# A change to a kernel

A Trainium2 kernel in raw Bass. Each change is traced through the code before it is run; then its result is given, and at the end why.

## The inputs

From the reference program:

~~~python
D_MODEL = 2048
BATCH = 1
SEQ = 256
DEPTH = 1
GRID_W = 64
CTX_LEN = 256
MIX_W = D_MODEL
GDN_W = MIX_W // 2
HYENA_W = MIX_W - GDN_W
GDN_HEADS = 8
GDN_HEAD_DIM = GDN_W // GDN_HEADS
GDN_CONV = 5
GDN_CHUNK = 64
HYENA_CONV = 3
HYENA_EMB = 33
HYENA_FILTER_W = 64
HYENA_DECAY_TARGET = 1e-2
HYENA_FAST_PCT = 0.3
HYENA_SLOW_PCT = 1.5
D_FF = ((8 * D_MODEL // 3 + 255) // 256) * 256
EPS = 1e-6
COL_K = 0
COL_V = COL_K + GDN_W
COL_Q = COL_V + GDN_W
COL_BETA = COL_Q + GDN_W
COL_Z = COL_BETA + 4 * GDN_HEADS
COL_HY = COL_Z + GDN_W
IN_COLS = COL_HY + 3 * HYENA_W
kernel_name = "hybrid_gdn_hyena_prefix_dit_block"
~~~

The reference program's inputs, by name, type and shape:

~~~text
x: float32 [1, 256, 2048]
c: float32 [1, 2048]
ctx: float32 [1, 256, 2048]
c_ctx: float32 [2048]
w_mod: float32 [1, 2048, 12288]
b_mod: float32 [1, 12288]
norm_pre_mix: float32 [1, 2048]
norm_post_mix: float32 [1, 2048]
norm_pre_ffn: float32 [1, 2048]
norm_post_ffn: float32 [1, 2048]
w_in: float32 [1, 2048, 7200]
conv_qkv: float32 [1, 5, 3072]
a_log: float32 [1, 2, 8]
dt_bias: float32 [1, 2, 8]
gdn_norm: float32 [1, 128]
conv_hy: float32 [1, 3, 3072]
conv_hy_b: float32 [1, 3072]
filt_w1: float32 [1, 33, 64]
filt_b1: float32 [1, 64]
filt_freq1: float32 [1, 64]
filt_w2: float32 [1, 64, 64]
filt_b2: float32 [1, 64]
filt_freq2: float32 [1, 64]
filt_w3: float32 [1, 64, 64]
filt_b3: float32 [1, 64]
filt_freq3: float32 [1, 64]
filt_w4: float32 [1, 64, 2048]
hyena_bias: float32 [1, 1024]
w_out: float32 [1, 2048, 2048]
w_gate: float32 [1, 2048, 5632]
w_up: float32 [1, 2048, 5632]
w_down: float32 [1, 5632, 2048]
~~~

## The kernel

This version passes the check below. Parts that the changes do not touch are left out, as marked.

~~~python
from contextlib import ExitStack
import numpy as np
import concourse.bass as bass
from concourse import mybir
F32 = mybir.dt.float32
F32R = mybir.dt.float32r
BF16 = mybir.dt.bfloat16
I32 = mybir.dt.int32
ALU = mybir.AluOpType
ACT = mybir.ActivationFunctionType
P = 128
D = 2048
KT_N = D // P
SEQ = 256
# ... lines 15 to 66 left out
    def at(self, t):
        p = next(p for p in reversed(list(self.phases.values())) if t >= p.base)
        return p, (t - p.base) // p.n, (t - p.base) % p.n
# ... lines 70 to 84 left out
        before = sum(1 for t in range(p.base) if self.raw[t] == s)
# ... lines 86 to 103 left out
    C, S = np.cos(t * w), np.sin(t * w)
# ... lines 105 to 118 left out
def build(nc, A, out):
    ctx = ExitStack()
    with ctx:
        base0 = (nc.sbuf_base + 63) // 64 * 64
        KB = 1024
        def at(name, kb, shape, dt=F32):
            return nc.alloc_sbuf_tensor_at(name, shape, dt, offset=base0 + int(kb * KB))
# ... lines 126 to 137 left out
        tabs = at("tabs", 126, [P, 7, NCHUNK, 2 * HEADS])
        gt = at("g_tok", 123.25, [P, NCHUNK, 2 * HEADS])
        vec = at("vectors", 127.75, [P, 4, KT_N])
        modc = at("mod", 128, [P, 2, 96])
        bmod = at("bmod", 128.75, [P, 96])
        taps = at("taps", 129.125, [P, HEADS, 15])
        hytaps = at("hytaps", 129.625, [P, HEADS, 9])
        hybias = at("hy_biases", 129.90625, [P, HEADS, 3])
        small = at("small", 130, [P, 64])
        cvec = at("c_vec", 130.5, [P, 3, 2 * KT_N])
        hv = [at(f"head_vectors{u}", kb, [P, 7 * NCHUNK * 2]) for u, kb in enumerate((131, 205.0625))]
        gst = at("g_static", 131.25, [P, 2, 2, NCHUNK])
        gtr = at("g_tok_hi_lo", 123.5, [P, 2, NCHUNK, 2 * HEADS], F32R)
        ss = at("sumsq", 131.375, [P, 4, 6])
        ct = at("head_taps", 131.5, [P, 15])
        hct = at("hy_taps", 131.625, [P, 12])
        mct = at("middle_taps", 131.5625, [P, 3])
        hmct = at("hy_middle_taps", 131.6875, [P, 6])
        scal = at("scales", 131.75, [P, 2, 2, KT_N])
        mixf = at("mix_f32", 132, [P, HEADS, SEQ])
        x0 = at("hy_x0", 140, [P, HEADS, SEQ])
        silu = [at("k_silu", 140, [P, 2, SEQ]), at("v_silu", 142, [P, 2, SEQ]), at("q_silu", 144, [P, 1, SEQ])]
        th = at("conv_tanh", 145, [P, 2, SEQ])
        zbuf = at("z_raw", 147, [P, SEQ])
        utok = at("u_tok", 148, [P, 2, HY_CH])
        pre = at("pre_conv", 156, [P, 2, SEQ + 4])
        cx1 = at("hy_x1", 158.0625, [P, SEQ])
        cvh = at("hy_v", 159.0625, [P, SEQ])
        zs = at("z_silu", 160.0625, [P, SEQ])
        G0_ = 161.0625
        qT = at("q_T", G0_, [P, 2, P])
        bA, bM, bY, bDT, bD, bBeta = (at(n, G0_ + 1 + 2 * q, [P, NCHUNK, P])
                                      for q, n in enumerate(("A", "M", "YT", "DT", "D", "beta_rows")))
        ex = at("decay_kq", G0_ + 13, [P, 2, P])
        ktok, vtok, kT, qe = ([at(f"{n}{u}", G0_ + 14 + 8 * u + 2 * q, [P, NCHUNK, P]) for u in range(2)]
                              for q, n in enumerate(("k_tok", "v_tok", "k_T", "qe")))
        bZ = [at(f"Z{d}", G0_ + 30 + 2 * d, [P, NCHUNK, P]) for d in range(2)]
        att, bS, vt = ([at(f"{n}{d}", G0_ + 34 + 2 * q + d, [P, 2, P]) for d in range(2)] for q, n in enumerate(("attn", "S", "v_new")))
        vs = [at(f"v_scaled{d}", G0_ + 40 + 0.5 * d, [P, P]) for d in range(2)]
        oraw = at("o_raw", G0_ + 41, [P, 2, P])
        strict = at("strict_squares", 204.0625, [P, 2, P])
        trir = at("triangles", 205.75, [P, 2, P], F32R)
        bMr, bYr, bDTr, bDr = (at(n, G0_ + 1 + 2 * q, [P, NCHUNK, P], F32R)
                               for q, n in ((1, "g_f_hi"), (2, "g_b_lo"), (3, "g_f_lo"), (4, "g_b_hi")))
        rqe = at("q_scales", 205.3125, [P, 4])
        ssb = at("sumsq_o", 205.375, [P, 4, 2])
        xc = at("xc", 156, [P, KT_N, TOK])
        xsq = [at(f"x_sq{u}", kb, [P, 4, TOK]) for u, kb in enumerate((188, 148))]
        rr = at("rms", 192, [P, 3, TOK])
        rows = at("mod_rows", 198, [P, TOK])
        cpad = at("c_padded", 201.0625, [P, KT_N, 32])
        sel = at("row_select", 203.0625, [P, 2])
        mraw = [at(f"w_mod_raw{s}", kb, [P, TILE]) for s, kb in enumerate((88, 104, 96, 112, 64, 72, 140, 188, 24, 148))]
        mraw_h = [at(f"w_mod_raw_h{j}", kb, [P, TILE]) for j, kb in enumerate((164, 172, 180, 148))]
        MOD_SLOT = [0, 1, 2, 3, 4, 5, 6, 0, 1, 2, 3, 4, 5, 9, 6, 0, 4, 5, 6, 4, 5, 7, 8, 6, 4, 8, 6, 4, 8, 5, 4, 6]
        macc_h = at("w_mod_sum_h", 80, [P, 512])
        mpiece_h = [at(f"w_mod_piece_h{s}", 82 + 2 * s, [P, 512]) for s in range(3)]
        macc_o = at("w_mod_sum_o", 148, [P, 4, 512])
        mtile_o = [at(f"w_mod_tile_o{s}", 188 + 8 * s, [P, TILE]) for s in range(2)]
        macc_d = at("w_mod_sum_d", 22, [P, 512])
        mpiece_d = [at(f"w_mod_piece_d{s}", 24 + 2 * s, [P, 512]) for s in range(4)]
        gb = at("gate_rows", 158.0625, [P, 2, TOK])
        filt = at("filt", 8, [P, 2, 2 * HY_CH])
        dft_f = at("dft_front", 24, [P, 2, 2, SEQ])
        fm = at("filter_mlp", 28, [P, 4, SEQ])
        hb0 = at("hy_bias", 36, [1, HY_CH])
        fw = at("filter_w", 40, [P, 3 * FW + 2 * HY_CH])
        ab = at("taps_sum_diff", 48, [P, 2, 2, HY_CH])
        kri_f = [at(f"k_re_im_front{part}", kb, [P, 2, 4, SEQ]) for part, kb in enumerate((132, 148))]
        win = at("window", 80, [P, 2, HY_CH])
        wrates = at("window_rates", 32, [1, HY_CH])
        fv = at("filter_v", 207.0625, [FW, 8])
        kri = at("k_re_im", 32, [P, KT_N, TOK])[:, :, SEQ:]
        dft = at("dft", 80, [P, 4, 2, SEQ])
        pp = [[at(f"prod{part}{f}", kb, [P, HY_CH]) for f, kb in enumerate(kbs)]
              for part, kbs in enumerate(((162.0625, 166.0625), (170.0625, 179.0625)))]
        hyt = at("hy_products", 175.0625, [P, 2, 2, SEQ])
        mh = at("mix_hi", 0, [P, KT_N, SEQ], F32R)
        ml = at("mix_lo", 16, [P, KT_N, SEQ], F32R)
        xres = at("x_res", 32, [P, KT_N, SEQ])
# ... lines 218 to 223 stand in the diff
        h2h, h2l = h2[:, :, 0], h2[:, :, 1]
        fhi = at("ff_hi", 131.75, [P, FF_T, SEQ], F32R)
        flo = (at("ff_lo_a", 48, [P, 12, SEQ], F32R), at("ff_lo_b", 175.75, [P, 32, SEQ], F32R))
        fs = at("ff_silu", 60, [P, 2, SEQ])
        fa = at("ff_act", 62, [P, 2, SEQ])
        gs = at("ff_gate", 120, [P, 2, SEQ])
        uh = at("ff_up", 122, [P, 2, SEQ])
        scal2 = at("scales2", 131, [P, 3, KT_N])
        dn = at("down_out", 0, [P, 2, D])
        dsq = at("down_sq", 16, [P, 2, 512])
        r3 = at("rms3", 21, [P, 4, 2])
        dss = at("down_sumsq", 21.0625, [P, 4, 2])
        rdiag = at("rms_diagonal", 20, [P, 2, P])
        res = at("result", 48, [P, KT_N, SEQ])
        G = [ctx.enter_context(nc.psum_tensor(f"g{i}", [P, 512], F32)) for i in range(6)]
        O = [ctx.enter_context(nc.psum_tensor(f"o{i}", [P, 512], F32)) for i in range(2)]
        GA = Phase("gates", 1, 1, [2], [1])
        H0, Hf = Phase("head0", 3, 1, [2, 1, 0], [0, 3, 0]), Phase("heads_first", 6, 1, [1, 0] * 3, [1, 0] * 3)
        H = Phase("heads", 12, 3, [1, 0] * 6, [1, 0] * 6, joined=True)
        HT = Phase("heads_tail", 11, 1, [1, 0] * 5 + [1], [1, 0] * 5 + [1])
        W0, W = Phase("out0", 2, 1), Phase("out", 14, 1)
        Fa0 = Phase("ffa0", 4, 1, [2, 0, 1, 2], [0, 2, 1, 0])
        Fa, Fb = Phase("ffa", 4, 5, RAW_OF_4, [1, 0] * 2), Phase("ffb", 4, 16, RAW_OF_4, [1, 0] * 2)
        DN_TILES = FF_T // 4
        DN = Phase("down", 44, 1, split=[1, 0] * 22, loads=[2 if q in (2, 5, 8) else 1 for q in range(DN_TILES)] * 4)
        st = Stream([GA, H0, Hf, H, HT, W0, W, Fa0, Fa, Fb, DN])
        st.plan()
        N_CONST, N_HEAD_CONST = 2, 6
        in_order = lambda a, p, first: (A[a], [first + j for j in range(p.n)], p.n)
        of_heads = lambda h: [7 * (h + 1) + j for j in range(3)] + [7 * h + j for j in range(3, 6)]
        src = {"gates": in_order("w_gates_t", GA, 0), "head0": in_order("w_heads_t", H0, 0),
               "heads_first": (A["w_heads_t"], of_heads(0), 0), "heads": (A["w_heads_t"], of_heads(1) + of_heads(2), 14),
               "heads_tail": (A["w_heads_t"], [7 * HEADS - 4, 7 * HEADS - 3, 7 * HEADS - 2] + [7 * h + 6 for h in range(HEADS)], 0),
               "out0": in_order("w_out_t", W0, 0), "out": in_order("w_out_t", W, 2),
               "ffa0": in_order("w_ff_t", Fa0, 0), "ffa": in_order("w_ff_t", Fa, 4),
               "ffb": in_order("w_ff_t", Fb, 24)}
        DNK = 11
        kri_d = nc.dram_tensor("k_re_im_spilled", (P, KT_N, SEQ), F32, kind="Internal").ap()
        landed = [sem(f"raw_landed{s}") for s in range(RAW_SLOTS)]
        hi_ready, lo_ready, w_used = sem("w_hi_ready"), sem("w_lo_ready"), sem("w_tile_used")
        head_consts_in = sem("head_consts_in")
        c_in, consts_in, res_in, stored = sem("c_in"), sem("consts_in"), sem("res_in"), sem("stored")
        x_in = [sem(f"x_in{j}") for j in range(4)]
        cs_ready, cs_act, xsq_done, xsum_done, xn_done = sem("c_ready"), sem("c_act"), sem("x_squared"), sem("x_summed"), sem("x_normed")
        xsq_used, xsum_rows = sem("x_sq_used"), sem("x_sum_rows")
        mod_landed = [sem(f"mod_landed{s}") for s in range(len(mraw))]
        lev_in, rates_in, rates_pe, win_ready = sem("lev_in"), sem("window_rates_in"), sem("window_rates_spread"), sem("window_ready")
        mod_used, rows_out, rows_t, mod_cols = sem("mod_tile_used"), sem("mod_rows_out"), sem("mod_rows_t"), sem("mod_cols")
        mpiece_landed, mtile_landed, dpiece_landed = ([sem(f"mod_{n}_landed{s}") for s in range(c)]
                                                      for n, c in (("head", 3), ("out", 2), ("down", 4)))
        first_landed, first_used = [sem(f"mod_first_landed{j}") for j in range(4)], sem("mod_first_used")
        mtile_done, macc_used = sem("mod_late_piece_done"), sem("mod_sum_used")
        scal_ready, hx_ready, h_hi, h_lo = sem("scales_ready"), sem("h_ctx_scaled"), sem("h_hi_ready"), sem("h_lo_ready")
        gates_act, gates_dve, gates_t = sem("gates_act"), sem("gates_dve"), sem("gates_pe")
        evac, taps_done, tanh_st, silu_done = sem("head_tile_out"), sem("conv_taps_done"), sem("conv_tanh"), sem("silu_done")
        z_tanh, zs_done, uh_t, uh_out = sem("z_tanh"), sem("z_silu_done"), sem("uh_transposed"), sem("uh_out")
        inv_pe, inv_act, inv_dve = sem("inverse_pe"), sem("inverse_act"), sem("inverse_dve")
        beta_rows, att_done = sem("beta_rows"), sem("attention_done")
        scan_pe, scan_act, scan_dve = ([sem(f"scan_{n}_{m}") for m in "fb"] for n in ("pe", "act", "dve"))
        o_pe, o_act, o_dve = sem("o_pe"), sem("o_act"), sem("o_dve")
        filt_in, filt_in2, fl_pe, fl_act, fl_dve = (sem("filter_mlp_in"), sem("filter_in"), sem("filter_pe"), sem("filter_act"),
                                                    sem("filter_dve"))
        filt_zero = sem("filter_first_back_tap_zero")
        filt_pad, filt_in_w = sem("filter_rows_padded"), sem("filter_inner_weights_in")
        kri_out, kri_in, dft_in = sem("k_re_im_stored"), sem("k_re_im_back"), sem("dft_back")
        hy_u, hy_p, hy_b, hy_y = sem("hyena_transformed"), sem("hyena_products"), sem("hyena_back"), sem("hyena_out")
        y_hi, y_lo, mix_hi, mix_lo = sem("hyena_hi"), sem("hyena_lo"), sem("mix_hi_ready"), sem("mix_lo_ready")
        wo_free, wo_sq, wo_sum, post1 = sem("out_bank_free"), sem("out_sq"), sem("out_sq_used"), sem("res_done")
        r_ln, r_exp, r_done, h2_s = sem("rms2_log_ready"), sem("rms2_first_ready"), sem("rms2_ready"), sem("h2_scaled")
        s2_sq, s2_sum, h2_f, h2_hi, h2_lo = sem("res_sq"), sem("res_sq_used"), sem("h2_f32"), sem("h2_hi"), sem("h2_lo")
        ff_half, ff_gate = sem("ff_half_out"), sem("ff_gate_summed")
        ff_silu, ff_act, ff_hi, ff_lo = sem("ff_silu"), sem("ff_act"), sem("ff_hi"), sem("ff_lo")
        dn_free, dn_sq, dn_y, dn_r = sem("down_banks_free"), sem("down_sq"), sem("down_last_out"), sem("down_rms_ready")
        dn_t, fin = sem("down_turned"), sem("result_ready")
        LV = range(1, 7)
        STEPS = {"ip": ["tok", "dec", "dT", "kT", "qT", "kk", "u"] + [x for l in LV for x in (f"DN{l}", f"Y{l}", f"UT{l}") if x != "DN1"],
                 "ia": ["lf0", "lf1", "vt", "sq", "e1", "e2", "qn", "kT", "qT", "qe"] + [x for l in LV for x in (f"X{l}", f"Y{l}") if x != "X1"],
                 "iv": ["hv", "nr", "kt", "A", "U0", "D1", "ag"] + [x for l in LV for x in (f"M{l}", f"DT{l}", f"D{l}") if x != "D1"] + ["Z"],
                 "sp": ["z0", "s0", "k1", "z1", "s1", "k2", "z2", "s2", "k3", "z3"],
                 "sa": ["vs0", "vs1", "vs2", "vn2", "vn3"],
# ... lines 304 to 349 left out
        IDN, TRI, ONES = sq[:, 0], (sq[:, 1], sq[:, 2]), sq[:, 3]
# ... lines 351 to 409 left out
        def column_sums(pe, n, sums, bank, b0, b1):
            pe.wait_ge(mtile_done, n)
            for b in range(b0, b1):
                last = pe.matmul(bank[:, SEQ + b:SEQ + b + 1], sums[b // 4][:, b % 4 * P:(b % 4 + 1) * P], ONES[:, 0:1],
# ... lines 414 to 594 left out
        def gates_pe(pe, slot):
# ... lines 596 to 600 left out
            elif slot == 3:
# ... lines 602 to 604 left out
                pe.matmul(G[2][:, 0:64], ONES, gt[:, :, :], start=True, stop=True).then_inc(gates_t, 1)
# ... lines 606 to 665 left out
        def _(pe):
# ... lines 667 to 689 left out
                last.then_inc(rows_t, 1)
            def gates_part(k0, k1):
                if k0 == 0:
                    tile_ready(pe, GA, 0, 0)
                for k in range(k0, k1):
                    pe.wait_ge(h_lo, k + 1)
                    last = mm3(pe, G[2][:, :TOK], GA.split[0], k, hh[:, k, :], hl[:, k, :], k == 0, k == KT_N - 1)
                return last
            def squares(j):
                pe.wait_ge(xsq_done, j + 1)
                for kk in range(4):
                    last = pe.matmul(G[0][32 * kk:32 * kk + 32, :], ONES[:, 0:32], xsq[j % 2][:, kk], start=(j == 0), stop=(j == 3))
                last.then_inc(xsq_used, 1)
            def squares_sum():
                pe.wait_ge(xsum_rows, 1)
                pe.matmul(G[2][:, :], ONES, rr[:, 2], start=True, stop=True).then_inc(xsum_done, 1)
            def mlp(l):
                filter_mlp_pe(pe, l)
            def taps_(s0, s1):
                for s in range(s0, s1):
                    filter_taps_pe(pe, s)
            def spectrum(n):
                filter_dft_pe(pe, n // 2, n % 2)
            def first_chunk(j):
                pe.wait_ge(first_landed[j], 16)
                for kk in range(4):
                    last = pe.matmul(G[5][32 * kk:32 * kk + 32, :], cpad[:, 4 * j + kk], mraw_h[j][:, kk * 512:(kk + 1) * 512],
                                     start=(j == 0), stop=(j == 3))
                last.then_inc(first_used, 1)
            def spin(n):
                for _ in range(n):
                    pe.matmul(G[5][:, :], ONES, sqt[:, 0:4 * P], start=True, stop=True)
            def rates():
                pe.wait_ge(rates_in, 16)
                for n in range(2):
                    last = pe.matmul(G[1 + n][:, :], ONES[0:1, :], wrates[:, n * 512:(n + 1) * 512], start=True, stop=True)
                last.then_inc(rates_pe, 1)
            def spectra(n0, n1):
                for n in range(n0, n1):
                    spectrum(n)
            def k_part(k0, k1):
                head_piece(pe, H0, 0, 0, "k", k0, k1)
            def v_part(k0, k1):
                head_piece(pe, H0, 0, 1, "v", k0, k1)
            def q_part(k0, k1):
                head_piece(pe, H0, 0, 2, "q", k0, k1)
            pe.wait_ge(c_in, 32)
            rates()
            mlp(0)
            mlp(1)
            pe.wait_ge(cs_ready, 1)
            chunk(0, lambda: (squares(0), squares(1), mlp(2)), lambda: (squares(2), spin(2), taps_(0, 3)),
                  lambda: (squares(3), squares_sum(), taps_(3, 8)))
            chunk(1)
            chunk(2, lambda: spectra(0, 2), lambda: spectra(2, 3), lambda: spectra(3, 5), lambda: spectra(5, 7))
            chunk(3, lambda: spectra(7, 8), lambda: spectra(8, 10), lambda: spectra(10, 11), lambda: spectra(11, 13))
            chunk(4, lambda: spectra(13, 15), lambda: spectra(15, 16), lambda: gates_part(0, 2), lambda: gates_part(2, 4))
            chunk(5, lambda: k_part(0, 2), lambda: k_part(2, 4), lambda: gates_part(4, 6), lambda: gates_part(6, 8))
            chunk(6, lambda: k_part(4, 6), lambda: k_part(6, 8), lambda: gates_part(8, 10), lambda: gates_part(10, 12))
            chunk(7, lambda: k_part(8, 10), lambda: k_part(10, 12), lambda: v_part(0, 2))
            rows_to_columns(7)
            v_part(2, 8)
            gates_part(12, KT_N).then_inc(w_used, 1)
            k_part(12, KT_N)
            v_part(8, KT_N)
            first_chunk(0)
            gates_pe(pe, 1)
            q_part(0, 4)
            first_chunk(1)
            gates_pe(pe, 3)
            q_part(4, 8)
            first_chunk(2)
            q_part(8, 12)
            first_chunk(3)
            q_part(12, KT_N)
            head_pe(pe, Hf, 0, 0, 0, 0)
            for i in range(H.iters):
                head_pe(pe, H, i, 0, 2 * i + 1, 1)
                head_pe(pe, H, i, 6, 2 * i + 2, 0)
            tail_pe(pe)
# ... lines 770 to 788 stand in the diff
            column_sums(pe, HEAD_PIECES + 16, sums, G[2], 0, 8)
            keep_warm(18)
            column_sums(pe, HEAD_PIECES + 32, sums, G[2], 8, 16).then_inc(macc_used, 1)
            keep_warm(12)
            pe.wait_ge(post1, 1)
            keep_warm(4)
            for k in range(KT_N):
                pe.wait_ge(s2_sq, k // 4 + 1 if k < 12 else k - 8)
                pe.matmul(G[3][:, :SEQ], ONES, xsq2[:, k % 8], start=(k == 0), stop=(k == KT_N - 1)).then_inc(s2_sum, 1)
                if k in (3, 7):
                    keep_warm(3)
            keep_warm(8)
            pe.wait_ge(r_done, 2)
            keep_warm(6)
            def ff_tiles(p, i, m0, j0=0):
                for j in range(j0, 4):
                    tile_ready(pe, p, i, j)
                    b = (O[0], O[1], G[2], G[3])[j]
                    pe.wait_ge(ff_act, m0 + 2 * i + j // 2 + 1)
                    for k in range(KT_N):
                        last = mm_pair(pe, b, p.split[j], k, h2[:, k], h2h[:, k], k == 0, k == KT_N - 1)
                    last.then_inc(w_used, 1)
            tile_ready(pe, Fa0, 0, 1)
            pe.wait_ge(ff_act, 1)
            for k in range(KT_N):
                pe.wait_ge(h2_lo, k + 1)
                for j in range(2):
                    last = mm_pair(pe, O[j], Fa0.split[j], k, h2[:, k], h2h[:, k], k == 0, k == KT_N - 1)
                    if k == KT_N - 1:
                        last.then_inc(w_used, 1)
            ff_tiles(Fa0, 0, 0, 2)
            with pe.Fori(0, Fa.iters) as i:
                ff_tiles(Fa, i, 2)
            with pe.Fori(0, Fb.iters) as i:
                ff_tiles(Fb, i, 12)
            for i in range(DN.iters):
                for j in range(DN.n):
                    n, q = DN_GROUP(i, j)
                    tile_ready(pe, DN, i, j)
                    if q == 0 and n < 2:
                        pe.wait_ge(ff_act, FF_T + n + 1)
                    elif q == 0:
                        pe.wait_ge(dn_free, n - 1)
                    if n == 0 and q in (0, DN_TILES - 1):
                        pe.wait_ge(ff_lo, FF_T - 4 if q == 0 else FF_T)
                    for kk in range(4):
                        k = 4 * q + kk
                        lo = flo[0][:, k] if k < 12 else flo[1][:, k - 12]
                        for t in range(2):
                            rows_ = slice(t * P, (t + 1) * P)
                            last = mm_tokens(pe, DN_BANKS[n % 2][t], DN.split[j], kk, fhi[:, k, rows_], lo[:, rows_],
                                             k == 0, k == FF_T - 1)
                    last.then_inc(w_used, 1)
                    if q == DN_TILES - 2:
                        mod_column_sum(pe, HEAD_PIECES + 48 + 16 * n, [macc_d], G[4])
            pe.wait_ge(dn_r, 2)
            pe.wait_ge(dn_y, 2)
            for m, b in enumerate(TURN_BANKS):
                for k in (2 * m, 2 * m + 1):
                    for t in range(2):
                        last = pe.matmul(b[:, (k % 2) * SEQ + t * P:(k % 2) * SEQ + (t + 1) * P], dn[:, t, k * P:(k + 1) * P],
                                         rdiag[:, t], start=True, stop=True)
                last.then_inc(dn_t, 1)
        def inverse_act(act, h, u, step):
            if step[:2] == "lf":
                d = int(step[2])
                w_iv(act, h, "hv")
                w_ip(act, h - 1, "UT6")
                for part, g in enumerate(((bMr, bDTr), (bDr, bYr))[d]):
                    for c in range(NCHUNK):
                        last = act.activation(g[:, c], strict[:, d], ACT.Copy, scale=gst[:, part, d, c:c + 1])
            elif step == "be":
                w_iv(act, h - 1, "A")
                for c in range(NCHUNK):
                    last = act.activation(bBeta[:, c], TRI[1], ACT.Identity, scale=hvv[u][:, BETA_GAP, c, 0:1],
                                          bias=hvv[u][:, BETA, c, 1:2])
                last.then_inc(beta_rows, 1)
                return
            elif step == "vt":
                w_ip(act, h, "tok")
# ... lines 869 to 928 left out
        def _(act):
# ... lines 930 to 1151 left out
            def out_act(p, j, m):
                refill(act, split_hi, p, 0, j)
                act.copy(ot[:, m], O[j % 2][:, :SEQ])
                if m >= 2:
                    act.wait_ge(wo_sum, m - 1)
                act.activation(osq[:, j % 2], O[j % 2][:, :SEQ], ACT.Square).then_inc(wo_sq, 1)
# ... lines 1158 to 1163 left out
            def out_last(j):
                m = KT_N - 2 + j
                tile_done(act, W, 0, W.n - 2 + j)
                act.wait_ge(wo_sum, m - 1)
                act.activation(osq[:, j], O[j][:, :SEQ], ACT.Square).then_inc(wo_sq, 1)
                act.copy(ot[:, m], O[j][:, :SEQ])
                act.sem_inc(wo_free, 1)
                if j == 1:
                    root_guess(wo_sum, G[0])
                refill(act, split_hi, W, 0, W.n - 2 + j)
                if j == 1:
                    act.wait_ge(r_done, 1)
                    act.activation(r2[:, 2, 0:1], ONES[:, 0:1], ACT.Ln)
# ... lines 1177 to 1187 left out
            for j in range(W.n - 2):
                out_act(W, j, j + 2)
            act.activation(r2[:, 0, 0:1], ONES[:, 0:1], ACT.Ln)
# ... lines 1191 to 1206 left out
            act.activation(fs[:, 0, 0:1], ONES[:, 0:1], ACT.Silu)
# ... lines 1208 to 1240 left out
        mulv, addv, subv = ALU.mult, ALU.add, ALU.subtract
        def conv(e, dst, pre, taps_of, n):
            w = dst.shape[-1]
            for t in range(n):
                if t != n // 2:
                    if t:
                        e.drain()
                    last = e.scalar_tensor_tensor(out=dst, in0=pre[..., t:t + w], scalar=taps_of(t), in1=dst, op0=mulv, op1=addv)
            return last
        def mod_piece(v, k, raw_, acc):
            c = cvec[:, 2, 2 * k:2 * k + 1]
            if k:
                last = v.scalar_tensor_tensor(out=acc, in0=raw_, scalar=c, in1=acc, op0=mulv, op1=addv)
# ... lines 1254 to 1274 left out
        def modulation(v, n, chunks, count, bank):
            v.wait_ge(macc_used, count)
            w = 4 * chunks
            v.tensor_tensor(modc[:, 0, bass.ds(4 * n + 32, w)], bank[:, SEQ:SEQ + w], bmod[:, bass.ds(4 * n + 32, w)], addv)
        def inverse_dve(v, h, u, step):
# ... lines 1280 to 1286 left out
            elif step == "nr":
                w_ia(v, h, "sq")
                v.tensor_scalar(ss[:, 1], ss[:, 0], 0.25, EPS, mulv, addv)
# ... lines 1290 to 1343 left out
        def scan_dve_(v, h, u, step):
            if step == "nb":
                v.wait_ge(o_act, h + 1)
                v.tensor_scalar(ssb[:, 1, 0:2], ssb[:, 3, 0:2], 1.0 / HD, EPS, mulv, addv)
# ... lines 1348 to 1373 left out
            for d in BOTH:
                c = ORDER[d][n]
                if step[0] == "S":
# ... lines 1377 to 1379 left out
                    else:
                        last = v.scalar_tensor_tensor(out=bS[d][:, (n + 1) % 2], in0=bS[d][:, n % 2],
                                                      scalar=hvv[u][:, E_LAST, c, d:d + 1], in1=F[d][:, at_chunk(2)],
                                                      op0=mulv, op1=addv)
                else:
                    w_sp(v, d, h, f"k{n}")
                    last = v.scalar_tensor_tensor(out=vt[d][:, 0], in0=F[d][:, at_chunk(1)],
                                                  scalar=hvv[u][:, NEG_BETA_EG, c, d:d + 1], in1=vt[d][:, 0], op0=mulv, op1=addv)
                last.then_inc(scan_dve[d], 1)
        def filter_mlp_dve(v, l):
            v.wait_ge(fl_pe, l + 1)
            v.tensor_scalar(fm[0:FW, 1], G[3][0:FW, 0:SEQ], fv[:, 2 * l:2 * l + 1], fv[:, 2 * l + 1:2 * l + 2], addv, mulv)
            v.drain()
            v.tensor_scalar(fm[0:FW, 2], fm[0:FW, 1], 1 / (2 * np.pi), 12582912.0, mulv, addv)
            v.drain()
            v.tensor_scalar(fm[0:FW, 2], fm[0:FW, 2], 12582912.0, None, subv)
            for c in TWO_PI:
                v.drain()
                v.scalar_tensor_tensor(out=fm[0:FW, 1], in0=fm[0:FW, 2], scalar=-c, in1=fm[0:FW, 1], op0=mulv, op1=addv)
# ... lines 1399 to 1407 left out
        def filter_sums_dve(v):
            v.drain()
            v.tensor_tensor(filt[0:1, 0, 0:HY_CH], filt[0:1, 0, 0:HY_CH], hb0[:], addv)
            v.wait_ge(filt_zero, 1)
            v.drain()
            for t in range(2):
                v.tensor_tensor(ab[:, 0, t], filt[:, t, 0:HY_CH], filt[:, t, HY_CH:], addv)
# ... lines 1415 to 1417 left out
        def _(v):
# ... lines 1419 to 1421 left out
            v.scalar_tensor_tensor(out=cvec[:, 2], in0=cvec[:, 1], scalar=1.0, in1=cvec[:, 0], op0=addv, op1=mulv)
            v.tensor_tensor(sel[:], IDN[:, 0:2], IDN[:, 32:34], addv)
# ... lines 1424 to 1428 left out
            v.tensor_tensor(sel[:], sel[:], IDN[:, 64:66], addv)
            v.drain()
            v.tensor_tensor(sel[:], sel[:], IDN[:, 96:98], addv)
            v.tensor_copy(cpad[:, :, 0:2], cvec[:, 2].rearrange("p (k q) -> p k q", q=2)).then_inc(cs_ready, 1)
            def mod_columns(m):
                c0 = 4 * (m // 2) + 16 * (m % 2)
                v.wait_ge(rows_t, m + 1)
                v.tensor_tensor(modc[:, :, c0:c0 + 4], G[1][:, 0:8].rearrange("p (b q) -> p q b", q=2),
                                bmod[:, c0:c0 + 4].unsqueeze(1).broadcast_to([P, 2, 4]), addv).then_inc(mod_cols, 1)
            def h_scales(i):
                v.drain()
                for s_ in range(2):
                    last = v.scalar_tensor_tensor(out=scal[:, s_, 0, 4 * i:4 * i + 4], in0=modc[:, s_, 16 + 4 * i:20 + 4 * i],
                                                  scalar=1.0, in1=vec[:, 0, 4 * i:4 * i + 4], op0=addv, op1=mulv)
                last.then_inc(scal_ready, 1)
                v.drain()
                for k in range(4 * i, 4 * i + 4):
                    v.tensor_scalar(xc[:, k, SEQ:TOK], xc[:, k, SEQ:TOK], scal[:, 1, 0, k:k + 1], modc[:, 1, k:k + 1],
                                    mulv, addv).then_inc(hx_ready, 1)
# ... lines 1448 to 1459 left out
            v.tensor_scalar(rr[:, 1], G[2][:, :], 1.0 / D, EPS, mulv, addv)
# ... lines 1461 to 1492 left out
            v.tensor_scalar(gb[0:16, 0], gb[0:16, 0], 0.5, 0.5, mulv, addv)
            v.scalar_tensor_tensor(out=gb[32:48, 1], in0=gb[32:48, 0], scalar=0.0, in1=gb[32:48, 1], op0=ALU.max, op1=addv)
# ... lines 1495 to 1510 left out
            def conv_silu(h, t):
                v.wait_ge(tanh_st, 3 * h + (t + 1))
                n = silu[t].shape[1]
                v.scalar_tensor_tensor(out=silu[t][:], in0=th[:, 0:n], scalar=1.0, in1=silu[t][:],
                                       op0=addv, op1=mulv).then_inc(silu_done, 1)
            def z_silu(h):
                v.wait_ge(z_tanh, h + 1)
                v.scalar_tensor_tensor(out=zs[:], in0=zs[:], scalar=1.0, in1=zbuf[:], op0=addv, op1=mulv).then_inc(zs_done, 1)
# ... lines 1519 to 1557 left out
            def head_dve(p, i, j0, g, u):
# ... lines 1559 to 1586 left out
                        scan_dve_(v, g - 1, 1 - u, step)
                def pc(k0, k1):
                    head_pieces(v, 0 if p is Hf else i + 1 - u, u, k0, k1)
                def mod():
                    modulation(v, g + 5, 1, g + 1, F[1])
                def late_row():
                    if p is Hf:
                        v.wait_ge(rows_t, 9)
                        v.tensor_tensor(modc[:, 0, 48:52], F[1][:, 0:8:2], bmod[:, 48:52], addv)
                inv("hv"); pc(0, 1); scan("v0"); pc(1, 3); late_row(); rp(); scan("S0"); pc(3, 4); scan("v1"); pc(4, 5); scan("w1"); pc(5, 6)
                inv("nr"); scan("S1"); pc(6, 7); inv("kt"); inv("bb"); scan("v2"); pc(7, 9); scan("w2"); cc(); pc(9, 10); inv("A")
                scan("v3"); inv("U0"); pc(10, 11); inv("D1"); inv("ag"); scan("S2"); inv("M1"); pc(11, 12); inv("DT1"); scan("w3")
                cv(0); inv("M2"); inv("DT2"); re(0); inv("D2"); scan("nb"); inv("M3"); inv("DT3"); re(1); at_(); inv("D3")
                inv("M4"); cv(1); inv("DT4"); re(2); cv(2); inv("D4"); sm(0); pc(12, 13); inv("M5"); inv("DT5"); re(3); pc(13, 14)
                inv("D5"); sm(1); inv("M6"); pc(14, 15); inv("DT6"); pc(15, 16); cv(4); re(4); inv("D6"); sm(2); scan("mix")
                cv(5); mod(); zm(); inv("Z")
                v.drain()
            def tail_dve():
                g, u = HEADS - 1, 1
                def re(t):
                    refill(v, split_lo, HT, 0, t)
                def cv(t):
                    if t == 1:
                        conv_hy(HT, 0, t, cx1[:], lambda q: hytaps[:, g, q:q + 1])
                    elif t == 2:
                        conv_hy(HT, 0, t, cvh[:], lambda q: hytaps[:, g, 3 + q:4 + q], cx1[:])
                    else:
                        conv_hy(HT, 0, t, x0[:, t - 3], lambda q: hytaps[:, t - 3, 6 + q:7 + q])
                def zm():
                    z_silu(g)
                def at_():
                    attention_dve(v, g)
                def inv(step):
                    inverse_dve(v, g, u, step)
                def scan(step):
                    scan_dve_(v, g - 1, 1 - u, step)
                def scan2(step):
                    scan_dve_(v, g, u, step)
                def hp(q):
                    c, f = q // 2, q % 2
                    b, part = chunks_of((X, Y)[f], 2), slice(c * SEQ, (c + 1) * SEQ)
                    if q == 0:
                        v.wait_ge(kri_in, 16)
                    v.wait_ge(hy_u, q + 1)
                    for n in range(2):
                        v.tensor_tensor(hyt[:, n], b, mid(kri[:, 8 * n + 4 * f + c], 2), mulv)
                    v.drain()
                    v.tensor_tensor(pp[0][f][:, part], hyt[:, 0, 0], hyt[:, 1, 1], addv)
                    v.tensor_tensor(pp[1][f][:, part], hyt[:, 1, 0], hyt[:, 0, 1], subv).then_inc(hy_p, 1)
                    v.drain()
                def hy(c):
                    v.drain()
                    v.wait_ge(hy_b, c + 1)
                    v.tensor_tensor(x0[:, 2 * c:2 * c + 2], chunks_of(Z, 2), x0[:, 2 * c:2 * c + 2], mulv).then_inc(hy_y, 1)
                def yl(c):
                    v.wait_ge(y_hi, c + 1)
                    k = 8 + 2 * c
                    v.tensor_tensor(ml[:, k:k + 2], x0[:, 2 * c:2 * c + 2], mh[:, k:k + 2].bitcast(F32), subv).then_inc(y_lo, 1)
                def ml_(h0, h1):
                    v.wait_ge(mix_hi, 1 if h0 == 0 else 2)
                    v.tensor_tensor(ml[:, h0:h1], mixf[:, h0:h1], mh[:, h0:h1].bitcast(F32), subv).then_inc(mix_lo, 1)
                v.wait_ge(w_used, st.tile(HT, 0, 0))
                split_lo(v, HT, 0, 1)
                inv("hv"); scan("v0"); scan("S0"); scan("v1"); scan("w1"); scan("v2"); scan("S1"); scan("w2"); inv("nr")
                scan("S2"); inv("kt"); inv("bb"); scan("v3"); scan("w3"); re(0); inv("A"); inv("U0"); inv("D1"); re(1); inv("ag")
                inv("M1"); inv("DT1"); scan("nb"); inv("M2"); inv("DT2"); inv("D2"); cv(1); inv("M3"); re(2)
                inv("DT3"); inv("D3"); scan("mix"); inv("M4"); cv(2); inv("DT4"); inv("D4"); re(3); zm(); inv("M5")
                inv("DT5"); inv("D5"); cv(3); inv("M6"); at_(); inv("DT6"); inv("D6"); re(4); inv("Z"); scan2("v0"); hp(0)
                scan2("v1"); scan2("S0"); cv(4); scan2("w1"); hp(1); scan2("v2"); re(5); scan2("S1"); cv(5); hp(2)
                scan2("w2"); hy(0); re(6); hp(3); hp(4); scan2("S2"); cv(6); scan2("v3"); re(7); scan2("w3"); hp(5); cv(7)
                hp(6); hp(7); re(8); cv(8); scan2("nb"); hy(1); cv(9); re(9); yl(0); yl(1); hy(2); scan2("mix"); ml_(0, 7)
                cv(10); hy(3); ml_(7, 8); yl(2); yl(3); re(10)
                v.drain()
            v.drain()
            first_dve()
            head_dve(Hf, 0, 0, 0, 0)
            v.wait_ge(kri_out, 32)
            for i in range(H.iters):
                head_dve(H, i, 0, 2 * i + 1, 1)
                head_dve(H, i, 6, 2 * i + 2, 0)
# ... lines 1667 to 1672 stand in the diff
            def split_half(s):
                p, i, j = third_ff
                v.wait_ge(hi_ready, st.tile(p, i, j) + 1)
                half = slice(s * TILE // 2, (s + 1) * TILE // 2)
                return v.tensor_tensor(wlo[p.split[j]][:, half], raw[p.raw[j]][:, half],
                                       whi[p.split[j]][:, half].bitcast(F32), subv)
            def row_rms(sums, n, meanwhile=None):
                v.wait_ge(r_ln, n)
                v.tensor_scalar(r2[:, 1], sums[:, :SEQ], 1.0 / D, EPS, mulv, addv)
                if meanwhile:
                    meanwhile()
                v.drain()
                v.wait_ge(r_exp, n)
                return newton_step(v, r2[:, 0], r2[:, 1], r2[:, 2])
            tile_done(v, W, 0, W.n - 2)
            split_lo(v, *first_ff)
            row_rms(G[0], 1).then_inc(r_done, 1)
            out_pieces(v, 15, 16)
            for k0 in range(0, KT_N, 4):
                v.tensor_tensor(ot[:, k0:k0 + 4], ot[:, k0:k0 + 4], mid(r2[:, 0], 4), mulv)
            modulation(v, 0, 4, HEADS, G[2])
            v.drain()
            v.tensor_tensor(scal2[:, 0], modc[:, 0, 32:48], vec[:, 1], mulv)
            v.scalar_tensor_tensor(out=scal2[:, 1], in0=modc[:, 0, 64:80], scalar=1.0, in1=vec[:, 2], op0=addv, op1=mulv)
            v.wait_ge(res_in, 16)
            v.drain()
            for k in range(KT_N):
                v.scalar_tensor_tensor(out=xres[:, k], in0=ot[:, k], scalar=scal2[:, 0, k:k + 1], in1=xres[:, k],
                                       op0=mulv, op1=addv).then_inc(post1, 1)
            split_lo(v, *second_ff)
            row_rms(G[3], 2, lambda: split_half(0)).then_inc(r_done, 1)
            v.drain()
            def h2_rms(k0, k1):
                v.wait_ge(h2_s, k0 // 4 + 1)
                v.tensor_tensor(h2f[:, k0:k1], h2f[:, k0:k1], mid(r2[:, 0], k1 - k0), mulv).then_inc(h2_f, k1 - k0)
            def h2_rest(k0, k1):
                for k in range(k0, k1):
                    v.wait_ge(h2_hi, k + 1)
                    v.scalar_tensor_tensor(out=h2l[:, k], in0=h2f[:, k], scalar=modc[:, 0, 48 + k:49 + k],
                                           in1=h2h[:, k].bitcast(F32), op0=addv, op1=subv).then_inc(h2_lo, 1)
            h2_rms(0, 2)
            h2_rms(2, 4)
            h2_rest(0, 2)
            h2_rms(4, 8)
            h2_rest(2, 6)
            h2_rms(8, 12)
            h2_rest(6, 10)
            h2_rms(12, 16)
            split_half(1).then_inc(lo_ready, 1)
            h2_rest(10, 16)
            v.drain()
            def ff_dve(p, i, m0, lo, l0):
                for u in range(2):
                    m = m0 + 2 * i + u
                    gate, up = ((O[0], O[1]), (G[2], G[3]))[u]
                    v.wait_ge(ff_half, 2 * m + 1)
                    v.tensor_tensor(gs[:, u], gate[:, :SEQ], gs[:, u], addv).then_inc(ff_gate, 1)
                    refill(v, split_lo, p, i, 2 * u)
                    v.wait_ge(ff_half, 2 * m + 2)
                    v.tensor_tensor(uh[:, u], up[:, :SEQ], uh[:, u], addv)
                    refill(v, split_lo, p, i, 2 * u + 1)
                    v.drain()
                    v.wait_ge(ff_silu, m + 1)
                    v.tensor_tensor(fa[:, u], uh[:, u], fs[:, u], mulv).then_inc(ff_act, 1)
                    v.wait_ge(ff_hi, m + 1)
                    v.tensor_tensor(lo[:, bass.ds(m - l0, 1), :], fa[:, u:u + 1], fhi[:, bass.ds(m, 1), :].bitcast(F32),
                                    subv).then_inc(ff_lo, 1)
            ff_dve(Fa0, 0, 0, flo[0], 0)
            with v.Fori(0, Fa.iters) as i:
                ff_dve(Fa, i, 2, flo[0], 0)
            with v.Fori(0, Fb.iters - 1) as i:
                ff_dve(Fb, i, 12, flo[1], 12)
            ff_dve(Fb, Fb.iters - 1, 12, flo[1], 12)
            for i in range(DN.iters):
                for j in range(DN.n):
                    n, q = DN_GROUP(i, j)
                    refill(v, split_lo, DN, i, j)
                    if q < 9:
                        down_pieces(v, n, *((2 * q, 2 * q + 2) if q < 7 else (q + 7, q + 8)))
                    if q == DN_TILES - 2:
                        v.drain()
                        modulation(v, 12 + n, 1, HEADS + 1 + n, G[4])
                    if n == 3 and q == DN_TILES - 2:
                        v.wait_ge(dn_sq, 6)
                        v.tensor_tensor(r3[:, 0], dss[:, 0], dss[:, 1], addv)
                        v.drain()
                        v.tensor_tensor(scal2[:, 2], modc[:, 0, 80:96], vec[:, 3], mulv)
                        v.tensor_tensor(r3[:, 0], r3[:, 0], dss[:, 2], addv)
                        v.drain()
                        v.tensor_scalar(r3[:, 3], r3[:, 0], 1.0 / D, EPS, mulv, addv)
# ... lines 1763 to 1766 left out
            v.scalar_tensor_tensor(out=r3[:, 1], in0=dss[:, 3], scalar=1.0 / D, in1=r3[:, 3], op0=mulv, op1=addv)
# ... lines 1768 to 1771 left out
            for m, b in enumerate(TURN_BANKS):
                v.wait_ge(dn_t, m + 1)
                for k in (2 * m, 2 * m + 1):
                    v.scalar_tensor_tensor(out=res[:, k], in0=b[:, (k % 2) * SEQ:(k % 2 + 1) * SEQ], scalar=scal2[:, 2, k:k + 1],
                                           in1=xres[:, k], op0=mulv, op1=addv).then_inc(fin, 1)
# ... lines 1777 to 1828 left out
        def _(sp):
# ... lines 1830 to 1848 left out
            def stream(p):
                if p.iters <= 2:
                    for i in range(p.iters):
                        for j in range(p.n):
# ... lines 1853 to 1858 left out
                            if p is W and j == 2:
# ... lines 1860 to 1910 left out
            stream(W)
            j = W.n - 1
            sp.wait_ge(landed[W.raw[j]], st.landed(W, 0, j))
# ... lines 1914 to 1979 left out
~~~

## The check

Each version is built for the chip and then run in the instruction-level simulator with its race detector on. The run must end, and the outputs must be finite and agree with the reference within bounds. A version can fail by a data race, a semaphore race, a deadlock, NaN or inf, wrong values, a read of memory that it has not written, or a refusal by the build. The simulator fills memory that was never written with NaN and refuses most reads of bytes that still belong to an earlier tile. The race detector takes semaphore waits and drains, with what follows from them, as order. Queue order serves between TensorE's matmuls and transposes, except in the row-tile case below; on another engine it does not order a compute instruction's write after an earlier compute instruction's read, whatever the distance. It also counts as data races, when nothing orders them, two engines on one PSUM bank and 32-partition quadrant, reads included; two matmuls from different row tiles of one tiling mode into one bank and quadrant; and two Pool instructions in which different Q7 cores both read or both write the same 16 partitions, the cores being counted from each operand's start partition. A wait on an engine's compute instruction covers its earlier compute instructions. Most reads of SBUF or PSUM bytes last written under another tensor's name are refused, padding included.

## Change 1, to the kernel above

~~~diff
--- before.py
+++ after.py
@@ -218,6 +218,7 @@
         ot = at("proj_out", 48, [P, KT_N, SEQ])
         r2 = at("rms2", 164, [P, 3, SEQ])
         osq = at("o_sq", 167, [P, 2, SEQ])
+        osum = at("o_sq_sum", 169, [P, SEQ])
         xsq2 = at("x_res_sq", 140, [P, 8, SEQ])
         h2f = at("h2_unshifted", 170, [P, KT_N, SEQ])
         h2 = at("h2_hi_lo", 0, [P, KT_N, 2, SEQ], F32R)
@@ -770,19 +771,22 @@
             def out_tile(j):
                 tile_ready(pe, W, 0, j)
                 pe.wait_ge(wo_free, j + 3)
+                pe.wait_ge(wo_sq, j + 1)
                 for k in range(KT_N):
                     last = mm3(pe, O[j % 2][:, :SEQ], W.split[j], k, mh[:, k], ml[:, k], k == 0, k == KT_N - 1)
                 last.then_inc(w_used, 1)
-                sum_squares(j + 1, (j + 1) % 2, False)
             def sum_squares(m, u, first, last=False):
                 pe.wait_ge(wo_sq, m + 1)
                 pe.matmul(G[0][:, :SEQ], ONES, osq[:, u], start=first, stop=last).then_inc(wo_sum, 1)
             def keep_warm(n):
                 for _ in range(n):
                     pe.matmul(G[5][:, 0:P], ONES, IDN, start=True, stop=True)
-            sum_squares(0, 0, True)
             for j in range(W.n):
+                if j == W.n - 1:
+                    pe.wait_ge(wo_sum, KT_N - 2)
+                    pe.matmul(G[0][:, :SEQ], ONES, osum[:], start=True, stop=False)
                 out_tile(j)
+            sum_squares(KT_N - 2, 0, False)
             sums = [macc_o[:, n] for n in range(4)]
             keep_warm(2)
             sum_squares(KT_N - 1, 1, False, True)
@@ -1667,6 +1671,11 @@
             tail_dve()
             for n in range(KT_N - 2):
                 refill(v, split_lo, *((W0, 0, n) if n < 2 else (W, 0, n - 2)))
+                v.wait_ge(wo_sq, n + 1)
+                if n:
+                    v.tensor_tensor(osum[:], osum[:], osq[:, n % 2], addv).then_inc(wo_sum, 1)
+                else:
+                    v.tensor_copy(osum[:], osq[:, 0]).then_inc(wo_sum, 1)
                 out_pieces(v, n + 1 if n else 0, n + 2)
             first_ff, second_ff = st.refill(W, 0, W.n - 2)
             third_ff, = st.refill(W, 0, W.n - 1)
~~~

### Trace

1. The hunks in order.
 - Allocation: `osum` at 169 KB, `[P, SEQ]` F32, 1 KiB per partition.
 - PE, `out_tile`: gains `pe.wait_ge(wo_sq, j + 1)` and loses the trailing `sum_squares(j + 1, ...)`.
 - PE, loop: `sum_squares(0, 0, True)` is gone. Before tile 13 there is a wait for `wo_sum` 14 and one matmul of `osum` into `G[0]`. `sum_squares(KT_N - 2, 0, False)` follows the loop.
 - DVE: for n = 0..13, a wait for `wo_sq` n+1, a copy or an add into `osum` from `osq[:, n % 2]`, and an increment of `wo_sum`.

2. Space. `r2` is 164 to 167, `osq` is 167 to 169, `osum` is 169 to 170, and `h2f` starts at 170. Printed buffers with earlier use of 169..170 are `prod01` (166.0625 to 170.0625), `bDT`/`bDTr` (from 168.0625), the early `mraw_h` slots and `xc`. Does a reader of `prod01` still run when `osum` is first written? `hp` writes the products, the PE reads them for the back transforms, and DVE's `hy(3)` waits `hy_b` 4. That covers the PE's earlier instructions. `hy(3)` precedes the `v.drain()` that ends `tail_dve`, so DVE's own writes there are drained. `prod01` itself was written over `bDT` earlier. After use, `ff_hi` (131.75 to 175.75) covers `osum`, but only after the normalisation chain that follows `wo_sum`. No overlap in life is found.

3. First write and name. n = 0 does `v.tensor_copy(osum[:], osq[:, 0])`, a full 256-column write on 128 partitions. Every later read is under the name `osum`. The operands are F32 in SBUF from partition 0, and both adder inputs start in the same quadrant, so the warning on the Trainium skill's VectorE page about inputs from different quadrants does not apply.

4. `osq` slots. ACT's `out_act` at m >= 2 waits `wo_sum` m-1 before the Square.
 - m = 2 writes slot 0 after `wo_sum` 1, that is after DVE's n = 0 has read slot 0.
 - m = 7 waits 6, so n = 5 has read slot 1.
 - m = 14 in `out_last(0)` waits 13, so n = 12 has read slot 0.
 - m = 15 waits 14, so n = 13 has read slot 1.
 DVE's read of m is behind `wo_sq` m+1. Both directions are ordered.

5. Counts on `wo_sum`. DVE gives 1..14. The PE waits 14 at j = 13 and later gives 15 and 16 by `sum_squares(14)` and `sum_squares(15)`. Could a PE increment meet a wait meant for DVE? The PE increments only after seeing 14, so the two engines' increments are ordered. The highest DVE-directed wait is 14. `root_guess(wo_sum, G[0])` is left out, but the total is 16 as before: 14 + 2, with the last increment still on the last matmul into `G[0]`.

6. The O banks. Tile j writes `O[j % 2]`, whose previous content is m = j. The old order had `sum_squares(j)` wait `wo_sq` j+1 before tile j. The new explicit wait has the same value: j = 0 waits 1, j = 6 waits 7, j = 13 waits 14. The Square of m = j is ACT's last printed read of that bank, and the wait covers the earlier copy. The removed block's wait is therefore replaced exactly.

7. `G[0]`. One matmul with `start=True` on `osum`, then m = 14 with `start=False`, then m = 15 with `stop=True`. All write `[:, :SEQ]` on 128 partitions. By the Trainium skill's PSUM page, the first clears the bits over its bank and the later ones add. Between them tile 13 goes to `O[1]` and `keep_warm` to `G[5]`, which are other banks. The value is the ones-sum of the 14-tile sum plus the last two tiles, the same total in another rounding order.

8. Deadlock. Take DVE's n = 13.
 - Its refill waits on out-tile W 11 (m = 13) and on ACT's high split. Then it waits `wo_sq` 14.
 - ACT's m = 13 does its refill and copy, then waits `wo_sum` 12, which is DVE's n = 11, already past.
 - PE tile 13 then waits `wo_sum` 14. W tile 11 was issued two tiles earlier, and tile 12 needs no `wo_sum`.
 - For general n, the Square m = n needs tile n and `wo_sum` n-1, which DVE issued earlier.
 - Tile 13's low half comes from a DVE refill at or before n = 13, itself after `out_pieces` of n = 12, so the PE already depended on DVE that far.
 - `out_pieces(14, 15)` of n = 13 comes after the increment to 14.
 No cycle.

9. Same-engine read-after-write. The add at n+1 reads `osum` written at n, with no drain in the added lines. The Trainium skill's VectorE page warns that the pipeline DRAIN alone does not make this safe. Does the wait on `wo_sq` n+2 order it? The Square m = n+1 waits only `wo_sum` n, which is DVE's step n-1, so it is one step short. `refill` on tile n+1 does not visibly pass through step n either. Ordering must come from between the two adds.

10. What lies between the adds is `out_pieces(n...)` and the next `refill`, whose bodies are left out. The printed `mod_piece` does `v.scalar_tensor_tensor(out=acc, in0=raw_, ..., in1=acc, ...)`, a read-modify-write of the sum `macc_o`. Each successive piece of one sum needs the preceding one's result. `out_pieces(0, 2)` at n = 0 accumulates at least twice in one call, and each later n carries on.
 The two tile buffers `mtile_o` can chain piece k to k+2 through a load, not k to k+1. The sums must therefore be ordered by a drain or by a wait on DVE's own increment. That point lies in `out_pieces` or in `refill`, since nothing else runs between successive pieces in the former loop.
 - If it is at the start of a piece, it falls after the add of n and before the add of n+1.
 - If it is at a piece's end or in `refill`, the same holds.
 - If it is a wait on DVE's own piece increment and the counted piece comes after the add, that wait covers earlier DVE instructions, including the add.
 The new add sits after `refill` and before `out_pieces`, so every iteration crosses that point. For n = 0 to 1 it is crossed in `out_pieces(0, 2)`. For n = 12 to 13 it is crossed by `out_pieces(13, 14)` and the next refill. The suspicion closes by inference from code that already accumulates, though the line itself is unseen.

11. PE read of `osum`: `pe.wait_ge(wo_sum, KT_N - 2)` is 14, the increment attached to the add at n = 13, and no DVE write to `osum` follows. `sum_squares(14, 0)` reads slot 0 behind `wo_sq` 15, and slot 0 is not written again by ACT. `sum_squares(15, 1)` is likewise behind 16.

12. Weighing. Slots, counts, banks, liveness and progress all close. The riskiest access is the `osum` accumulation, ordered by the drain or wait that the read-modify-write chain `in1=acc` of `mod_piece` needs between each two adds. The forecast is that the version passes; the remaining doubt is the unseen body of `out_pieces`, where a race would show first.

Verdict before the run: it passes the check (chance of passing: 83 in 100).

### Result

The version passed the check.

## Why change 1 passed

A near version failed with a data race:

~~~text
PsumBankConflict: PSUM bank conflict (core 0): PE WRITE(o0) and the earlier Activation READ(o0) both use PSUM bank 6, partitions 0-31, and nothing orders them: the earlier instruction is Activation instruction #799 and engine PE is only synchronized with Activation instructions through #797.
Prior Instruction I-9299 : ACT Activation out=[dt.float32@o_sq_188_set:[[512, 128], [1, 256]]] in=[dt.float32@o0_set:[[512, 128], [1, 256]], 0, 1, 0] func=ActivationFunctionType.Square  update:S[out_sq]++1
[cut]
~~~

From that version to this one:

~~~diff
--- before.py
+++ after.py
@@ -772,4 +772,5 @@
                 tile_ready(pe, W, 0, j)
                 pe.wait_ge(wo_free, j + 3)
+                pe.wait_ge(wo_sq, j + 1)
                 for k in range(KT_N):
                     last = mm3(pe, O[j % 2][:, :SEQ], W.split[j], k, mh[:, k], ml[:, k], k == 0, k == KT_N - 1)
~~~

The place most easily broken is the reuse of the two O banks. Tile j overwrites `O[j % 2]`, which ACT empties with a copy and then a Square carrying `.then_inc(wo_sq, 1)`. In the earlier kernel the PE itself ran `sum_squares(j, ...)` before tile j, and its `pe.wait_ge(wo_sq, m + 1)` also protected the bank. The change moves that summing to DVE, so the wait leaves the PE queue with it. The added `pe.wait_ge(wo_sq, j + 1)` restores the same value at the same point: 1 at j = 0, 14 at j = 13.

The near version lacks just that line. Its message names PE WRITE(o0) against an Activation READ(o0), a Square that updates `out_sq`, instruction #799, with PE synchronized only through #797. So the waits left in `out_tile` did not reach the Square.

The rule is in the check and on the PSUM page: two engines on one bank and quadrant must be ordered, reads included. That page reports such overlaps raising an error on trn2; the near version on a chip is not run.

The PE also waits `wo_sum` 14 before reading `osum`, after all 14 DVE steps.

The trace in hindsight. The forecast was right. Step 6 decided it: it found that the removed block carried a PE wait and that the new wait has the same value; the near run confirms that this wait is needed. Steps 4, 5 and 8 recount correctly: `wo_sum` gets 14 increments from DVE and 2 from PE. Step 12 ranked the `osum` accumulation as riskiest, while the near run failed at the O bank. Step 10 rested on the left-out bodies of `out_pieces` and `refill`; the pass settles that the simulator found the adds ordered, but not by which line. Step 8's source for tile 13's low half was also unprinted. Step 5's `root_guess` stays unseen.

To carry over. When a consumer is moved off an engine, list the waits that its removed instructions made in that engine's queue, and check whether they also guarded the reuse of a PSUM bank that the engine still writes.
